# A change to a kernel

A Trainium2 kernel in raw Bass. Each change is traced through the code before it is run; then its result is given, and at the end why.

## The inputs

From the reference program:

~~~python
D_MODEL = 1024
BATCH = 1
SEQ = 512
DEPTH = 1
DEC_BATCH = 8
DEC_SEQ = 8
PAST_LEN = 2048
PAGE_SIZE = 128
SSM_WIDTH = D_MODEL // 2
SSM_GROUP = 16
SSM_GROUPS = SSM_WIDTH // SSM_GROUP
SSM_STATE = 64
DT_MIN = 0.001
DT_MAX = 0.1
SWA_HEADS = 8
SWA_KV_HEADS = 2
SWA_REP = SWA_HEADS // SWA_KV_HEADS
SWA_HEAD_DIM = 64
SWA_WIDTH = SWA_HEADS * SWA_HEAD_DIM
SWA_KV_WIDTH = SWA_KV_HEADS * SWA_HEAD_DIM
WINDOW = 128
REL_BUCKETS = 32
REL_MAX_DIST = 128
MEM_TOKENS = 256
MEM_HEADS = 4
MEM_HEAD_DIM = 128
MEM_WIDTH = MEM_HEADS * MEM_HEAD_DIM
N_BRANCHES = 3
IN_SPLITS = (SSM_WIDTH, SWA_WIDTH, SWA_KV_WIDTH, SWA_KV_WIDTH, MEM_WIDTH)
IN_COLS = sum(IN_SPLITS) + N_BRANCHES * D_MODEL
N_EXPERT_GROUPS = 4
EXPERTS_PER_GROUP = 8
N_EXPERTS = N_EXPERT_GROUPS * EXPERTS_PER_GROUP
TOP_K_IN_GROUP = 2
D_EXPERT = D_MODEL // 4
EPS = 1e-6
NEG_INF = -1e30
kernel_name = 'hybrid_s5_swa_sink_memx_hmoe_step'
~~~

The reference program's inputs, by name, type and shape:

~~~text
x_prompt: float32 [1, 512, 1024]
x_sample: float32 [8, 8, 1024]
cache_swa_k: float32 [1, 8, 128, 2, 64]
cache_swa_v: float32 [1, 8, 128, 2, 64]
state_ssm_re: float32 [1, 8, 32, 64]
state_ssm_im: float32 [1, 8, 32, 64]
cache_mem_k: float32 [1, 8, 256, 4, 128]
cache_mem_v: float32 [1, 8, 256, 4, 128]
mem_prompt: float32 [1, 256, 1024]
norm1_g: float32 [1, 1024]
w_in: float32 [1, 1024, 4864]
lam_re: float32 [1, 32, 64]
lam_im: float32 [1, 32, 64]
log_dt: float32 [1, 32]
bm_re: float32 [1, 32, 64, 16]
bm_im: float32 [1, 32, 64, 16]
cm_re: float32 [1, 32, 16, 64]
cm_im: float32 [1, 32, 16, 64]
d_skip: float32 [1, 512]
w_glu: float32 [1, 512, 512]
b_glu: float32 [1, 512]
sinks: float32 [1, 8]
rel_table: float32 [32, 8]
mem_norm_g: float32 [1, 1024]
w_mem_kv: float32 [1, 1024, 1024]
w_br_ssm: float32 [1, 512, 1024]
w_br_swa: float32 [1, 512, 1024]
w_br_mem: float32 [1, 512, 1024]
w_out: float32 [1, 1024, 1024]
norm2_g: float32 [1, 1024]
w_rg: float32 [1, 1024, 4]
b_rg: float32 [1, 4]
w_rexp: float32 [1, 1024, 32]
b_rexp: float32 [1, 32]
w_e_gate: float32 [1, 32, 1024, 256]
w_e_up: float32 [1, 32, 1024, 256]
w_e_down: float32 [1, 32, 256, 1024]
final_norm_g: float32 [1024]
~~~

## The kernel

This version passes the check below. Parts that the changes do not touch are left out, as marked.

~~~python
from contextlib import ExitStack
import concourse.bass as bass
from concourse import mybir
F32 = mybir.dt.float32
F32R = mybir.dt.float32r
U32 = mybir.dt.uint32
I32 = mybir.dt.int32
ALU = mybir.AluOpType
ACT = mybir.ActivationFunctionType
AX = mybir.AxisListType.X
P = 128
D = 1024
KT = D // P
NP_, NB, NQ = 512, 8, 8
T = NP_ + NB * NQ
TT = 5
ROWS = [128, 128, 128, 128, 64]
WROWS, WTOK = [64, 128, 128, 128, 128], [512, 0, 128, 256, 384]
# ... lines 19 to 26 left out
NE, DE = 32, 256
# ... lines 28 to 30 left out
BLK = NE + OVER
NPAIR, NPAIR_ALL = NE // 2, BLK // 2
# ... lines 33 to 42 left out
O_Z = 17408
O_O = 19712
O_H = O_Z
# ... lines 46 to 49 left out
O_RS, O_EPS, O_KTS = 30784, 30800, 30816
O_ID = 31360
# ... lines 52 to 54 left out
O_A = 34368
WORDS = 53136
REGIONS = [(0, O_TH), (O_TH, O_Z), (O_Z, O_A), (O_A, WORDS)]
# ... lines 58 to 78 left out
A_WG = O_A
# ... lines 80 to 94 left out
M_THE, M_HID, M_HT, M_YO = 26624, 27136, 27648, 28160
# ... lines 96 to 101 left out
SLOTS_E += [O_A + 14336, O_A + 16384, O_X, O_X + 2048, O_TH]
NSLOT = len(SLOTS_E)
assert max(SLOTS_E) + 2048 <= WORDS and O_X + 4096 <= O_TH
def plan_chunks():
# ... lines 106 to 114 stand in the diff
N_MAIN = 6 * NPAIR
N_CONST = 436
_at = [M_R]
def _take(n):
# ... lines 119 to 125 left out
R_SIDE = R_TM + 192
R_SEL = [O_X + 4096 + 128 * t for t in range(4)] + [R_SIDE]
assert R_SIDE + 512 <= O_A
R_NB, R_RA, R_OB, R_FL, R_OV = _take(96), _take(10), _take(10), _take(10), _take(10)
# ... lines 130 to 135 stand in the diff
    jobs = [f"u{t}" for t in range(TT)] + ["rsb"] + [f"kv{t}" for t in range(TT)] + ["kT"]
    jobs += [f"q{m}" for m in range(4)] + [f"K{i}" for i in range(8)]
    jobs += [f"VT{i}" for i in range(4)] + [f"U{i}" for i in range(4)] + [f"B{i}" for i in range(4)]
    jobs += [f"g0{d}" for d in range(8)] + [f"qm{m}" for m in range(4)] + [f"Y{i}" for i in range(4)]
    jobs += [f"g{j}" for j in range(EARLY)]
    jobs += [f"Z{i}" for i in range(4)] + [f"mm{i}" for i in range(4)] + ["kmT"]
# ... lines 142 to 163 left out
FILL = [1, 1, 1, 1, 1, 1, 1, 1, 1, 1, 2, 2, 4, 4, 4, 4]
def pieces_at(step):
    first = sum(FILL[:step])
    return PIECES[first:first + FILL[step]] if step < len(FILL) else PIECES[first:]
# ... lines 168 to 185 left out
def build(nc, small, ssm, h0, xT, x, memT, mem, wstream, wexp, bias, sbias, skT, sv, mkT, mv, cache_k, cache_v,
# ... lines 187 to 192 left out
    def regions(name, dtype):
        tensors = []
        with ExitStack() as stack:
            for i, (start, end) in enumerate(REGIONS):
                tensors.append(stack.enter_context(nc.sbuf_tensor(f"{name}{i}", [P, end - start], dtype)))
        return tensors
    sb, sr = regions("sb", F32), regions("sr", F32R)
    with ExitStack() as ctx:
        def sem(name):
            return ctx.enter_context(nc.semaphore(name))
        ps = [ctx.enter_context(nc.psum_tensor(f"ps{i}", [P, 1024], F32)) for i in range(4)]
        def view(tensors, off, dims, p0=0, pn=P):
            i = next(i for i, (_, end) in enumerate(REGIONS) if off < end) if isinstance(off, int) else 3
            start, end = REGIONS[i]
            if isinstance(off, int):
                assert off + sum(s * (n - 1) for s, n in dims if s > 0) < end
            return bass.AP(tensors[i], (off - start) + p0 * (end - start), [[end - start, pn]] + [[s, n] for s, n in dims])
        def at(off, *dims, p0=0, pn=P):
            return view(sb, off, dims, p0, pn)
        def r32(off, n):
            return view(sr, off, ((1, n),))
        def pat(i, off, *dims, p0=0, pn=P):
            return bass.AP(ps[i], p0 * 1024 + off, [[1024, pn]] + [[s, n] for s, n in dims])
        ident = at(O_ID, (1, 128))
        ps_ready = sem("ps_ready")
        ps_free = [sem(f"ps_free{i}") for i in range(4)]
        vec_step, act_step = sem("vec_step"), sem("act_step")
        w_ready = [sem(f"w_ready{i}") for i in range(RING)]
        w_used = sem("w_used")
        ld = {n: sem("ld_" + n) for n in ("small", "ssm", "const", "h0", "memT", "mem", "bias", "samp", "svn", "uc", "T",
                                          "rows", "wr", "gf")}
        ld_x4 = sem("ld_x4")
        ld_xT = [sem(f"ld_xT{i}") for i in range(4)]
        ld_row = [sem(f"ld_row{t}") for t in range(TT)]
        x_sq, consts_set, gx_ready, xn_ready = sem("x_sq"), sem("consts_set"), sem("gx_ready"), sem("xn_ready")
        rs_ready, diag_ready = sem("rs_ready"), sem("diag_ready")
        u_sb, kv_sb, kT_sb, kts_sb, q_sb = (sem(n) for n in ("u_sb", "kv_sb", "kT_sb", "kts_sb", "q_sb"))
        u_out, kvs_out, kz_out = sem("u_out"), sem("kvs_out"), sem("kz_out")
        ssm_act, ang_ready, par_ready, ssm_built = sem("ssm_act"), sem("ang_ready"), sem("par_ready"), sem("ssm_built")
        ks_sb, vt_sb, ug_sb = sem("ks_sb"), sem("vt_sb"), sem("ug_sb")
        scan, scanned = sem("scan"), sem("scanned")
        yc_sb, gelu_in, gelu_th, zc_ready, z_sb = sem("yc_sb"), sem("gelu_in"), sem("gelu_th"), sem("zc_ready"), sem("z_sb")
        qm_sb, memn, memsq, mkv_sb, kmT_sb, thg_sb, zz_ready = (sem(n) for n in (
            "qm_sb", "memn", "memsq", "mkv_sb", "kmT_sb", "thg_sb", "zz_ready"))
        qz_ready, sel_ready = sem("qz_ready"), sem("sel_ready")
        stat_ready, exp_ready, p_ready, pt_ready, o_sb = (sem(n) for n in (
            "stat_ready", "exp_ready", "p_ready", "pt_ready", "o_sb"))
        ld_kv = [sem(f"ld_kv{i}") for i in range(4)]
        gate_sb, gate_used, h_ready = sem("gate_sb"), sem("gate_used"), sem("h_ready")
        ss2, rt_ready, x2_ready, x2T_sb, gate_d, gate_e, m_onehot, oh_ready, idx_ready = (
            sem(n) for n in ("ss2", "rt_ready", "x2_ready", "x2T_sb", "gate_d", "gate_e", "m_onehot", "oh_ready", "idx_ready"))
        oh2_ready, tb2_ps, over_step, side_ready, wr_ready, rs_last, x2_gain = (
            sem(n) for n in ("oh2_ready", "tb2_ps", "over_step", "side_ready", "wr_ready", "rs_last", "x2_gain"))
        hi_ready, lo_ready, sel0_ready = sem("hi_ready"), sem("lo_ready"), sem("sel0_ready")
        xg_clear = sem("xg_clear")
        t_ready, svn_ready, up_sb, root_ready = sem("t_ready"), sem("svn_ready"), sem("up_sb"), sem("root_ready")
        k_out = [sem(f"k_out{i}") for i in range(4)]
        x2_out = [sem(f"x2_out{i}") for i in range(2)]
        ew_ready = [sem(f"ew_ready{i}") for i in range(NSLOT)]
        ew_used = sem("ew_used")
        xg_ready = [sem(f"xg_ready{i}") for i in range(2)]
        y_sent = [sem(f"y_sent{i}") for i in range(2)]
# ... lines 255 to 261 stand in the diff
            return J[job] % 4
        def filled(eng, job):
            eng.wait_ge(ps_ready, J[job] + 1)
        def free_count(job):
# ... lines 266 to 274 left out
        class Chain:
            def __init__(self, eng, step):
                self.eng, self.step, self.count, self.last = eng, step, {}, None
            def do(self, ins, to=None, value=None):
                to = self.step if to is None else to
                ins.then_inc(to, 1)
                self.count[id(to)] = self.count.get(id(to), 0) + 1
                self.last = (to, self.count[id(to)] if value is None else value)
            def free(self, ins, job):
                self.do(ins, ps_free[pair(job)], free_count(job))
            def settle(self):
                self.eng.wait_ge(*self.last)
        @block.sync
        def _(sp):
            sp.dma_start(at(O_SM, (1, N_SMALL)), small).then_inc(ld["small"], 16)
            for s in range(RING):
# ... lines 291 to 293 left out
                if s == 1:
                    for t in range(TT):
                        R = ROWS[t]
                        sp.dma_start(at(A_XR[t], (1, D), pn=R), x[t * 128:t * 128 + R, :]).then_inc(ld_row[t], 16)
                    sp.dma_start(at(A_XR[4], (1, D), p0=64, pn=64), x[512:576, :]).then_inc(ld_row[4], 16)
# ... lines 299 to 338 left out
            sp.wait_ge(xt_ps, NPAIR)
            load_gain()
            with sp.If(overflow(sp) > 0):
                for n in range(N_MAIN, len(CHUNKS)):
                    j = 2 * (CHUNKS[n][1] - NPAIR) + CHUNKS[n][3]
# ... lines 344 to 348 left out
                for s in range(2):
                    sp.wait_ge(y_sent[s], 16 * (NPAIR_ALL // 2))
            for s in range(2):
                sp.wait_ge(y_sent[s], 16 * (NPAIR // 2))
            for t in range(TT):
                R = WROWS[t]
                for k in range(2):
                    sp.dma_start(at(A_WG + t * 2048 + k * D, (1, D), pn=R),
                                 y_d[k * T + WTOK[t]:k * T + WTOK[t] + R, :]).then_inc(ld_row[t], 16)
            for t in range(TT):
                R = WROWS[t]
                sp.wait_ge(y_done, t + 1)
                sp.dma_start(out_y[WTOK[t]:WTOK[t] + R, :], at(O_H + t * D, (1, D), pn=R)).then_inc(y_st, 16)
            sp.wait_ge(y_st, 16 * TT)
        @block.tensor
        def _(pe):
# ... lines 365 to 378 left out
            def mm(*a, **kw):
                return signed(nc.tensor.matmul(*a, **kw))
            def three(out, w_hi, w_lo, x_hi, x_lo, start, stop, n=TH):
                mm(out, r32(w_hi, 128), r32(x_hi, n), start=start, stop=False)
                mm(out, r32(w_hi, 128), r32(x_lo, n), start=False, stop=False)
                return mm(out, r32(w_lo, 128), r32(x_hi, n), start=False, stop=stop)
            def turn_tile(*a):
                return signed(nc.tensor.transpose(*a))
            def columns(job, w, wstep, src, kts):
                take(job)
                p = pair(job)
                for half in range(2):
                    for kt in range(kts):
                        if job == "q0" and half == 0:
                            pe.wait_ge(xn_ready, kt + 1)
                        last = mm(pat(p, half * 512, (1, TH)), at(w + kt * wstep, (1, 128)),
                                  at(src + kt * T + half * TH, (1, TH)), start=(kt == 0), stop=(kt == kts - 1))
                return last
            def rows_of(job, off, w, wn, n, src, t, kts=KT, wstep=None, srcw=T):
                wstep = wn if wstep is None else wstep
                R = ROWS[t]
                for kt in range(kts):
                    if job == "u0" and off == 0:
                        pe.wait_ge(gx_ready, kt + 1)
                    last = mm(pat(pair(job), off, (1, n), pn=R), at(src + kt * srcw + t * 128, (1, R)),
                              at(w + kt * wstep, (1, n)), start=(kt == 0), stop=(kt == kts - 1))
                return last
            def side_by_side(job, src, ws):
                for kt in range(KT):
                    for i, (w, n) in enumerate(ws):
                        last = mm(pat(pair(job), 0, (1, n), p0=64 * i, pn=64), at(src + kt * T + 512, (1, 64)),
# ... lines 410 to 429 left out
            for t in range(TT):
                R = ROWS[t]
                last = mm(pat(pair("rsb"), t * 128, (1, R)), at(O_ONE, (1, 128), pn=R), at(O_DG + t * 128, (1, R), pn=R),
# ... lines 433 to 648 left out
            def piece(name):
# ... lines 650 to 656 left out
                if kind == "g":
                    half = "ab".index(name[-1])
# ... lines 659 to 661 left out
                    for kt in range(KT):
                        wo, xo = (n % 2) * 128 + kt * 256, kt * T + half * TH
                        if is_late(name):
                            last = three(pat(pair(name), 0, (1, TH)), wh + wo, w + wo, A_XH + xo, O_X + xo, kt == 0, kt == KT - 1)
                        else:
                            last = mm(pat(pair(name), 0, (1, TH)), at(w + wo, (1, 128)), at(O_X + xo, (1, TH)),
# ... lines 668 to 672 left out
                else:
# ... lines 674 to 678 left out
                    for half in range(2):
                        for kt in range(4):
                            wo, xo = (n % 4) * 512 + kt * 128, kt * T + half * TH
                            last = three(pat(pair(name), half * 512, (1, TH)), wh + wo, w + wo,
# ... lines 683 to 708 left out
            def turn_norm(t):
                R = WROWS[t]
                pe.wait_ge(h_ready, 4 * (t + 1))
                take(f"x2T{t}")
                for kt in range(KT):
                    last = turn_tile(pat(pair(f"x2T{t}"), kt * 128, (1, R)),
                                     at(O_H + t * D + kt * 128, (1, 128), pn=R), at(O_ID, (1, R), pn=R))
                last.then_inc(ps_ready, 1)
            def logits(t):
                R = WROWS[t]
# ... lines 719 to 722 left out
                for kt in range(KT):
                    last = mm(pat(pair(f"lg{t}"), 0, (1, 40), pn=R), at(M_X2T + (t % 2) * 1024 + kt * 128, (1, R)),
                              at(M_WR + kt * 40, (1, 40)), start=(kt == 0), stop=(kt == KT - 1))
                last.then_inc(ps_ready, 1)
            def ranks(t):
                R = WROWS[t]
# ... lines 729 to 731 left out
                last = mm(dst, at(R_TRI, (1, R), pn=R), at(R_M + t * 32, (1, 32), pn=R), start=True, stop=(t == 0))
                if t:
                    last = mm(dst, at(O_ONE, (1, R)), at(R_MC + (t - 1) * 32, (1, 32)), start=False, stop=True)
                last.then_inc(ps_ready, 1)
            def table(t):
                R = WROWS[t]
                pe.wait_ge(oh_ready, t + 1)
                take(f"tb{t}")
                for x in range(2):
                    for k in range(2):
                        last = mm(pat(pair(f"tb{t}"), 0, (1, 2 * NPAIR), p0=RB * x, pn=RB),
                                  at(R_RH + (t % 2) * 128 + k * RB, (1, RB), pn=R),
                                  at(R_EV + (t % 2) * 128 + k * 32 + x, (64, 2), (2, NPAIR), pn=R),
# ... lines 745 to 770 left out
            def first_rows(t):
                R = WROWS[t]
# ... lines 773 to 775 left out
                for kt in range(KT):
                    last = mm(pat(pair("xs"), kt * 128, (1, 128)), at(O_H + t * D + kt * 128, (1, 128), pn=R),
# ... lines 778 to 791 left out
            mm(pat(pair("cnt"), 0, (1, 32)), at(O_ONE, (1, 128)), at(R_MC + (TT - 1) * 32, (1, 32)),
# ... lines 793 to 799 left out
            def turn_rows(i):
                pe.wait_ge(xg_ready[i % 2], 16 * ((i + 1) // 2))
                wait_pos(pe, xT_sb, i)
                for kt in range(KT):
                    last = turn_tile(pat(0, kt * 128, (1, 128)), at(M_XG + (i % 2) * 1024 + kt * 128, (1, 128)), ident)
                last.then_inc(xt_ps, 1)
            def gate_up(i, h):
# ... lines 807 to 809 left out
                w = [weights_of(("gu", i, h, x)) for x in range(2)]
                for kt in range(4 * h, 4 * h + 4):
                    for x in range(2):
                        last = mm(pat(1, (i % 2) * 512, (1, 512), p0=RB * x, pn=RB),
# ... lines 814 to 820 left out
            def turn_hidden(i):
                pe.wait_ge(hid_ready, i + 1)
                wait_pos(pe, hT_sb, i)
                for c in range(2):
                    last = turn_tile(pat(2, c * 128, (1, 128)), at(M_HID + (i % 2) * 256 + c * 128, (1, 128)), ident)
                last.then_inc(hT_ps, 1)
            def down(i):
                pe.wait_ge(hT_sb, i + 1)
                wait_pos(pe, y_copied, i)
                w = [weights_of(("d", i, 0, x)) for x in range(2)]
                for half in range(2):
                    for c in range(2):
                        for x in range(2):
                            last = mm(pat(3, half * 512, (1, 512), p0=RB * x, pn=RB),
                                      at(M_HT + (i % 2) * 256 + c * 128 + RB * x, (1, RB)),
# ... lines 836 to 852 stand in the diff
                pe.wait_ge(ps_free[i], last_job // 4 + 1)
            def pairs(i0, i1):
                if i0:
# ... lines 856 to 862 stand in the diff
                pe.wait_ge(oh2_ready, 1)
                for x in range(2):
                    for n in range(10):
                        R = WROWS[n % TT]
# ... lines 867 to 873 stand in the diff
            fn = nc.scalar.activation
            for i in range(4):
                act.dma_start(at(O_XG + i * 2 * T, (1, 2 * T)), xT[:, i * 2 * T:(i + 1) * 2 * T]).then_inc(ld_xT[i], 16)
            act.dma_start(at(O_TH, (1, 2048)), ssm).then_inc(ld["ssm"], 16)
# ... lines 878 to 884 left out
            for t in range(TT):
                R = ROWS[t]
                act.wait_ge(ld_row[t], 16 if t < TT - 1 else 32)
# ... lines 888 to 890 left out
            fn(at(O_RS, (1, TT)), at(O_RS, (1, TT)), ACT.Sqrt, scale=1.0 / D, bias=at(O_EPS, (1, 1))).then_inc(root_ready, 1)
            def copy_out(job, dst, src, to, **kw):
                filled(act, job)
                c.free(fn(dst, src, ACT.Copy, **kw), job)
                act.wait_ge(*c.last)
                act.sem_inc(to, 1)
            def copy_sides(job, dst, n, to):
                filled(act, job)
                for i in range(2):
                    ins = fn(at(dst + i * n, (1, n), pn=64), pat(pair(job), 0, (1, n), p0=64 * i, pn=64), ACT.Copy,
                             scale=at(O_RS + 4, (1, 1), p0=64 * i, pn=64))
# ... lines 902 to 905 left out
                act.sem_inc(to, 1)
            act.wait_ge(rs_ready, 1)
            for t in range(TT - 1):
                R = ROWS[t]
                copy_out(f"u{t}", at(A_US + t * 512, (1, 512), pn=R), pat(pair(f"u{t}"), 0, (1, 512), pn=R), u_sb,
                         scale=at(O_RS + t, (1, 1), pn=R))
            copy_sides("u4", A_US + 4 * 512, 256, u_sb)
            for t in range(TT - 1):
                R = ROWS[t]
                copy_out(f"kv{t}", at(O_KV + t * 256, (1, 256), pn=R), pat(pair(f"kv{t}"), 0, (1, 256), pn=R), kv_sb,
                         scale=at(O_RS + t, (1, 1), pn=R))
            copy_sides("kv4", O_KV + 4 * 256, 128, kv_sb)
            copy_out("kT", at(O_KT, (1, T)), pat(pair("kT"), 0, (1, T)), kT_sb)
            for side in range(2):
                fn(at(O_KTS, (1, NP_), p0=64 * side, pn=64), at(O_KT, (1, NP_), p0=64 - 64 * side, pn=64), ACT.Copy)\
# ... lines 921 to 928 left out
            for d in range(8):
                filled(act, f"g0{d}")
                c.free(fn(at(O_TH + d * T, (TH, 2), (1, TH)), pat(pair(f"g0{d}"), 0, (512, 2), (1, TH)), ACT.Tanh, scale=0.5),
# ... lines 932 to 938 left out
            def early_gate(j):
                job = f"g{j}"
                filled(act, job)
                c.free(fn(at(O_UG + j * T, (TH, 2), (1, TH)), pat(pair(job), 0, (512, 2), (1, TH)), ACT.Tanh, scale=0.5), job)
            for i in range(4):
# ... lines 944 to 946 left out
                fn(at(A_GL + (i % 2) * 1024, (1, 1024), pn=NC), at(A_GL + (i % 2) * 1024, (1, 1024), pn=NC), ACT.Tanh,
                   scale=0.7978845608028654).then_inc(gelu_th, 1)
# ... lines 949 to 951 left out
            act.sem_inc(gate_sb, EARLY)
            for i in range(4):
                filled(act, f"Z{i}")
                for half in range(2):
                    ins = fn(at(O_Z + i * T + half * 4, (1, 4), (L, NC)), pat(pair(f"Z{i}"), half * 512, (NC, 4), (1, NC)),
                             ACT.Copy, scale=0.5)
                    if half:
# ... lines 959 to 962 left out
                act.sem_inc(z_sb, 1)
# ... lines 964 to 968 left out
            fn(at(O_RS + 8, (1, 2)), at(O_RS + 8, (1, 2)), ACT.Sqrt, scale=1.0 / D, bias=at(O_EPS, (1, 1))).then_inc(root_ready, 1)
            act.wait_ge(rs_ready, 2)
            for i in range(4):
                filled(act, f"mm{i}")
                c.do(fn(at(A_MKV + i * 256, (1, 256)), pat(pair(f"mm{i}"), 0, (1, 256)), ACT.Copy, scale=at(O_RS + 8, (1, 1))))
                copy_out(f"mm{i}", at(A_MKV + 1024 + i * 256, (1, 256)), pat(pair(f"mm{i}"), 512, (1, 256)), mkv_sb,
                         scale=at(O_RS + 9, (1, 1)))
            copy_out("kmT", at(A_KMT, (1, 1024)), pat(pair("kmT"), 0, (1, 1024)), kmT_sb)
            act.wait_ge(par_ready, 1)
            for m in range(4):
                filled(act, f"G{m}")
                c.free(fn(at(A_THG + m * T, (TH, 2), (1, TH)), pat(pair(f"G{m}"), 0, (512, 2), (1, TH)), ACT.Tanh, scale=0.5,
                          bias=at(O_SM + S_BG + m, (1, 1))), f"G{m}")
            act.wait_ge(*c.last)
            act.sem_inc(thg_sb, 1)
            def stat(n, k):
                return O_SM + S_ST + (n % 2) * 28 + 4 * k
            def exponentials(n):
# ... lines 987 to 997 left out
                else:
                    for m in range(4 if kind == "m" else 1):
                        ins = fn(at(sc + m * 256, (1, 256)), pat(pair(f"S{n}"), m * 256, (1, 256)), ACT.Exp, scale=MEM_SCALE,
# ... lines 1001 to 1004 left out
            def turned(n):
# ... lines 1006 to 1010 left out
                if kind == "ws":
                    c.do(fn(at(pt, (1, 512)), pat(p, 0, (1, 512)), ACT.Copy))
                    ins = fn(at(pt + 512, (1, 512), pn=8), pat(p, 512, (1, 512), pn=8), ACT.Copy)
                else:
                    w = 256 if kind == "ms" else (512 if kind == "w" and a == 0 else 1024)
                    ins = fn(at(pt, (1, w)), pat(p, 0, (1, w)), ACT.Copy)
                c.free(ins, f"T{n}")
                act.wait_ge(*c.last)
                act.sem_inc(pt_ready, 1)
            def output(n):
# ... lines 1021 to 1023 left out
                if kind == "w":
                    ins = fn(at(O_O + 2 * b * T + a * 128, (T, 2), (1, 128)), pat(p, 0, (128, 2), (1, 128)), ACT.Copy)
                elif kind == "m":
                    ins = fn(at(O_O + 2304 + a * 128, (T, 4), (1, 128)), pat(p, 0, (128, 4), (1, 128)), ACT.Copy)
                c.free(ins, f"O{n}")
                act.wait_ge(*c.last)
                act.sem_inc(o_sb, 1)
            def rotated(n):
# ... lines 1032 to 1037 left out
                for kv in range(2):
                    for side in range(2):
                        ins = fn(at(O_O + 2 * kv * T + 512, (NQ, NB), (T, 2), (1, NQ), p0=64 * side, pn=64),
                                 pat(pair(f"R{n}"), 8 * side, (32, NB), (16, 2), (1, NQ), p0=64 * kv, pn=64), ACT.Copy)
# ... lines 1042 to 1045 left out
                act.sem_inc(o_sb, 1)
            def gate_half(name):
                j, half = int(name[1:-1]), "ab".index(name[-1])
# ... lines 1049 to 1051 left out
                c.free(fn(at(gate_slot(j) + half * TH, (1, TH)), pat(pair(name), 0, (1, TH)), ACT.Tanh, scale=0.5), name)
                if half:
                    act.wait_ge(*c.last)
                    act.sem_inc(gate_sb, 1)
            def high_weights(block):
                b = block_index(block)
                act.wait_ge(w_ready[b % RING], 16 * (b // RING + 1))
                fn(r32(HI_AT[block], 2048), at(raw_at(b), (1, WB)), ACT.Copy).then_inc(hi_ready, 1)
            def high(dst, src, n):
                fn(r32(dst, n), at(src, (1, n)), ACT.Copy).then_inc(hi_ready, 1)
# ... lines 1062 to 1121 left out
            def copy_x2T(t):
                R = WROWS[t]
# ... lines 1124 to 1127 left out
            def shift(b):
                filled(act, f"w{b}0")
                fn(at(R_SIDE + b * 128, (1, 256), pn=64), pat(pair(f"w{b}0"), 0, (1, 256), p0=64, pn=64), ACT.Copy)\
                    .then_inc(side_ready, 1)
            for t in range(TT):
                R = WROWS[t]
# ... lines 1134 to 1142 left out
                fn(at(M_JUNK, (1, D), pn=R), at(O_H + t * D, (1, D), pn=R), ACT.Square, accum_out=ss).then_inc(ss2, 1)
                act.wait_ge(ss2, t + 1)
                fn(ss, ss, ACT.Sqrt, scale=1.0 / D, bias=at(O_EPS, (1, 1), pn=R)).then_inc(rt_ready, 1)
            act.wait_ge(rs_last, 1)
            act.wait_ge(x2_gain, 1)
            last = at(M_X2, (1, D), pn=WROWS[4])
            fn(last, last, ACT.Copy, scale=at(R_SS + 4, (1, 1), pn=WROWS[4])).then_inc(x2_ready, 1)
# ... lines 1150 to 1152 left out
            def rows_turned(i):
                act.wait_ge(xt_ps, i + 1)
                wait_pos(act, gu_ps, i - 1)
                fn(at(M_XGT + (i % 2) * 1024, (1, 1024)), pat(0, 0, (1, 1024)), ACT.Copy).then_inc(xT_sb, 1)
            def hidden_turned(i):
                act.wait_ge(hT_ps, i + 1)
                wait_pos(act, y_ps, i - 1)
                fn(at(M_HT + (i % 2) * 256, (1, 256)), pat(2, 0, (1, 256)), ACT.Copy).then_inc(hT_sb, 1)
            def gate(i):
                act.wait_ge(gu_ps, i + 1)
                wait_pos(act, hid_ready, i - 1)
                fn(at(M_THE + (i % 2) * 256, (1, 256)), pat(1, (i % 2) * 512, (1, 256)), ACT.Tanh, scale=0.5)\
                    .then_inc(th_ready, 1)
            def pairs(i0, i1):
                if i0:
                    rows_turned(i0)
                for i in range(i0, i1):
                    if i > i0:
                        hidden_turned(i - 1)
                    gate(i)
                    if i < i1 - 1:
# ... lines 1174 to 1187 stand in the diff
                act.wait_ge(y_sum, t + 1)
# ... lines 1189 to 1196 stand in the diff
            v = nc.vector
            def sm(k, n=32, p0=0, pn=P):
                return at(O_SM + S_T + 32 * k, (1, n), p0=p0, pn=pn)
            def op(ins, settle=True):
                c.do(ins)
                if settle:
                    c.settle()
# ... lines 1204 to 1227 left out
            c.settle()
# ... lines 1229 to 1233 left out
            c.settle()
            dve.sem_inc(diag_ready, 1)
# ... lines 1236 to 1273 left out
            c.settle()
# ... lines 1275 to 1280 left out
            c.settle()
            dve.sem_inc(xn_ready, 1)
# ... lines 1283 to 1299 left out
            for hf in range(2):
# ... lines 1301 to 1312 left out
                c.settle()
            filled(dve, "kv4")
            for hf in range(2):
# ... lines 1316 to 1326 left out
                c.settle()
# ... lines 1328 to 1330 left out
            for i in range(8):
# ... lines 1332 to 1338 left out
                c.settle()
                dve.sem_inc(ks_sb, 1)
# ... lines 1341 to 1356 left out
            dve.sem_inc(par_ready, 1)
# ... lines 1358 to 1368 left out
            c.settle()
# ... lines 1370 to 1400 left out
            dve.sem_inc(scanned, 1)
# ... lines 1402 to 1485 left out
            def select(n):
# ... lines 1487 to 1490 left out
                if UNITS[n][0] == "ws":
# ... lines 1492 to 1495 left out
                    dve.sem_inc(sel_ready, 1)
# ... lines 1497 to 1511 left out
            dve.sem_inc(qz_ready, 1)
# ... lines 1513 to 1585 left out
            def add_h(b, t):
                R, job = WROWS[t], f"w{b}{t}"
# ... lines 1588 to 1590 left out
                h = at(O_H + t * D + b * 256, (1, 256), pn=R)
                c.free(v.scalar_tensor_tensor(h, pat(pair(job), 0, (1, 256), pn=R), 0.5, h, ALU.mult, ALU.add), job)
                c.settle()
                dve.sem_inc(h_ready, 1)
            def add_sides(b):
                job = f"w{b}0"
                h = [at(O_H + (b + i) * 256, (1, 256), pn=64) for i in range(2)]
# ... lines 1598 to 1603 left out
                c.settle()
                dve.sem_inc(h_ready, 2)
            def inverse_norm(t):
                ss = at(R_SS + t, (1, 1), pn=WROWS[t])
                dve.wait_ge(rt_ready, t + 1)
                c.do(v.reciprocal(ss, ss), rs_last if t == TT - 1 else None)
                c.settle()
            def norm(t):
                R = WROWS[t]
# ... lines 1613 to 1621 left out
                c.do(v.scalar_tensor_tensor(at(M_X2 + (t % 2) * 1024, (1, D), pn=R), at(O_H + t * D, (1, D), pn=R),
                                            at(R_SS + t, (1, 1), pn=R), at(M_G2, (1, D), pn=R), ALU.mult, ALU.mult), x2_ready)
            def choose(t):
                R, lg, gm, ix = WROWS[t], R_LG + 40 * t, R_GM + 8 * t, R_IX + 8 * t
# ... lines 1626 to 1629 left out
                c.settle()
# ... lines 1631 to 1644 left out
                c.settle()
# ... lines 1646 to 1653 left out
            def place_rows(t):
                R, mk = WROWS[t], R_MK + 32 * t
# ... lines 1656 to 1658 left out
                c.settle()
                op(v.tensor_reduce(at(R_RA + t, (n5, 2), pn=R), at(R_TM, (32, 2), (1, 32), pn=R), AX, ALU.add))
                c.do(v.tensor_tensor(at(R_RH + (t % 2) * 128, (RB, 2), (1, RB), pn=R), at(R_ROW, (0, 2), (1, RB), pn=R),
                                     at(R_RA + t, (n5, 2), (0, RB), pn=R), ALU.is_equal), oh_ready)
            def select_first(t):
                R, mk, sel, tmp = WROWS[t], R_MK + 32 * t, R_SEL[t], R_SIDE + 128
                c.settle()
                for k in range(2):
                    op(v.scalar_tensor_tensor(at((sel, tmp)[k], (RB, 2), (1, RB), pn=R),
                                              at(R_RH + (t % 2) * 128 + k * RB, (0, 2), (1, RB), pn=R), at(R_SS + t, (1, 1), pn=R),
# ... lines 1669 to 1671 left out
            def first_turned():
# ... lines 1673 to 1675 left out
                c.settle()
                dve.sem_inc(xt_ps, 1)
                dve.sem_inc(xT_sb, 1)
            def add_table(t):
# ... lines 1680 to 1685 left out
                else:
                    c.free(v.scalar_tensor_tensor(at(M_IDX, (128, 2), (1, NPAIR)).bitcast(U32), pat(pair(f"tb{t}"), 0, (16, 2), (1, 16)),
                                                  -1.0, at(R_TB, (16, 2), (1, 16)), ALU.mult, ALU.add), f"tb{t}")
                c.settle()
# ... lines 1690 to 1720 left out
            dve.sem_inc(idx_ready, 1)
# ... lines 1722 to 1724 left out
            c.settle()
# ... lines 1726 to 1728 left out
            c.settle()
# ... lines 1730 to 1743 left out
            op(v.tensor_reduce(at(R_W0, (1, n5)), at(R_GE, (4, n5), (1, 4)), AX, ALU.add), False)
            op(v.tensor_scalar(at(R_W1, (1, n5)), at(R_ED, (1, n5)), 1.0, None, ALU.add))
            op(v.tensor_tensor(at(R_W0, (1, n5)), at(R_W0, (1, n5)), at(R_W1, (1, n5)), ALU.mult))
            op(v.reciprocal(at(R_W0, (1, n5)), at(R_W0, (1, n5))))
            op(v.tensor_scalar(at(R_W0, (1, n5)), at(R_W0, (1, n5)), 0.5, None, ALU.mult))
            op(v.tensor_tensor(at(R_W1, (1, n5)), at(R_W0, (1, n5)), at(R_ED, (1, n5)), ALU.mult))
            def hidden(i):
                dve.wait_ge(th_ready, i + 1)
                g, u = pat(1, (i % 2) * 512, (1, 256)), pat(1, (i % 2) * 512 + 256, (1, 256))
                th, hid = at(M_THE + (i % 2) * 256, (1, 256)), at(M_HID + (i % 2) * 256, (1, 256))
                v.scalar_tensor_tensor(th, th, 1.0, g, ALU.add, ALU.mult).then_inc(t_ready, 1)
                dve.wait_ge(t_ready, i + 1)
                wait_pos(dve, hT_ps, i - 1)
                v.tensor_tensor(hid, th, u, ALU.mult).then_inc(hid_ready, 1)
# ... lines 1758 to 1771 stand in the diff
            with dve.If(overflow(dve) > 0):
                ra, ob, fl, ov = (at(o, (1, 10)) for o in (R_RA, R_OB, R_FL, R_OV))
                op(v.tensor_tensor(at(R_TM, (32, 10), (1, 32)), at(R_MK, (32, 10), (1, 32)), at(ovo, (0, 10), (1, 32)), ALU.mult))
# ... lines 1775 to 1787 left out
                numbers(R_TB, NPAIR, OVER // 2)
                pairs(NPAIR, NPAIR_ALL)
                dve.wait_ge(ld["gf"], 32)
            c = main
            def combine(t):
# ... lines 1793 to 1803 stand in the diff
                h = at(O_H + t * D, (1, D), pn=R)
                ss = at(R_SS + 8 + t, (1, 1), pn=R)
                dve.wait_ge(rootf, t + 1)
                if t == 0:
                    dve.wait_ge(ld["gf"], 16)
# ... lines 1809 to 1818 stand in the diff
            def store(dst, src):
                pool.dma_start(dst, src).then_inc(out_st, 16)
                stores[0] += 1
            pool.wait_ge(consts_set, 3)
# ... lines 1823 to 1873 left out
            for t in range(TT):
                R = WROWS[t]
                filled(pool, ("p7", "p7", "p7", "p7", "p15")[t])
                pool.dma_start(at(O_H + t * D, (1, D), pn=R), x[WTOK[t]:WTOK[t] + R, :])\
# ... lines 1878 to 1882 left out
            for t in range(TT):
                R = WROWS[t]
                if t == TT - 1:
# ... lines 1886 to 1888 left out
                    nc.gpsimd.tensor_tensor(at(M_X2, (1, D), pn=R), at(O_H + t * D, (1, D), pn=R), at(M_G2, (1, D), pn=R),
# ... lines 1890 to 1898 left out
            def gather(i):
                wait_pos(pool, xt_ps, i - 1)
                pool.indirect_dma_start(
                    out=at(M_XG + (i % 2) * 1024, (1, D)), out_offset=None, in_=x2_d[:, :],
                    in_offset=bass.IndirectOffsetOnAxis(at(M_IDX + 128 + i, (1, 1)).bitcast(U32), 0),
# ... lines 1904 to 1909 stand in the diff
                    bounds_check=PAIRS - 1, oob_is_err=False).then_inc(y_sent[i % 2], 16)
            def pairs(i0, i1):
                if i0:
                    gather(i0)
                gather(i0 + 1)
                for i in range(i0, i1):
                    if i + 2 < i1:
                        gather(i + 2)
                    if i > i0:
                        scatter(i - 1)
                scatter(i1 - 1)
                for s in range(2):
                    pool.wait_ge(y_sent[s], 16 * (i1 // 2))
            pairs(0, NPAIR)
            with pool.If(overflow(pool) > 0):
# ... lines 1925 to 1935 stand in the diff
    return w.reshape(-1, P, w.shape[1]).transpose(1, 0, 2).reshape(P, -1)
def kernel(**inputs):
    import numpy as np
    import concourse.bacc as bacc
# ... lines 1940 to 1960 left out
    at = np.cumsum([0, 512, 512, 256, 512])
# ... lines 1962 to 1980 left out
    gu = cat([a["w_e_gate"][0], a["w_e_up"][0]], axis=2).reshape(NE, KT, P, 2 * DE).transpose(0, 2, 1, 3).reshape(NE, P, -1)
    dn = a["w_e_down"][0].reshape(NE, 2, P, D).transpose(0, 2, 1, 3).reshape(NE, P, -1)
    wexp = cat([gu, dn], axis=2)
# ... lines 1984 to 2028 left out
~~~

## The check

Each version is built for the chip and then run in the instruction-level simulator with its race detector on. The run must end, and the outputs must be finite and agree with the reference within bounds. A version can fail by a data race, a semaphore race, a deadlock, NaN or inf, wrong values, a read of memory that it has not written, or a refusal by the build. The simulator fills memory that was never written with NaN and refuses most reads of bytes that still belong to an earlier tile.

## Change 1, to the kernel above

~~~diff
--- before.py
+++ after.py
@@ -106,9 +106,8 @@
     chunks = []
     for first, end in ((0, NPAIR), (NPAIR, NPAIR_ALL)):
         for i in range(first, end + 1):
-            gate_up = [("gu", i, h, x) for h in range(2) for x in range(2)] if i < end else []
-            down = [("d", i - 1, 0, x) for x in range(2)] if i > first else []
-            chunks += down + gate_up if i == end - 1 else gate_up + down
+            chunks += [("gu", i, h, x) for h in range(2) for x in range(2)] if i < end else []
+            chunks += [("d", i - 1, 0, x) for x in range(2)] if i > first else []
     return chunks
 CHUNKS = plan_chunks()
 CHUNK_AT = {name: n for n, name in enumerate(CHUNKS)}
@@ -130,6 +129,8 @@
 R_W0, R_W1, R_SS = _take(TT), _take(TT), _take(16)
 R_RH, R_EV, R_TB = _take(256), _take(256), _take(64)
 R_BV, R_CNT = R_LG, R_TM
+R_DG = R_RH
+PE_TILES = {4: 0, 2: 2, 3: 1}
 assert 10 * OVER <= 40 * TT
 assert _at[0] <= O_Z
 def plan_jobs():
@@ -255,7 +256,7 @@
         xt_ps, xT_sb, gu_ps, th_ready, hid_ready, hT_ps, hT_sb, y_ps, y_copied = (
             sem(n) for n in ("xt_ps", "xT_sb", "gu_ps", "th_ready", "hid_ready", "hT_ps", "hT_sb", "y_ps", "y_copied"))
         ssf, rootf, y_sum, y_done, y_st = (sem(n) for n in ("ssf", "rootf", "y_sum", "y_done", "y_st"))
-        row_weighted, h_first = sem("row_weighted"), sem("h_first")
+        more_ps, y_rest, diag_w = sem("more_ps"), sem("y_rest"), sem("diag_w")
         out_st = sem("out_st")
         block = ctx.enter_context(nc.Block())
         def pair(job):
@@ -836,17 +837,20 @@
                                       at(w[x] + c * 1024 + half * 512, (1, 512)), start=(c == 0), stop=(c == 1))
                 last.then_inc(y_ps, 1)
                 owed.append((ew_used, 2))
+            def own_rows(t):
+                for half in range(2):
+                    mm(pat(PE_TILES[t], half * 512, (1, 512)), ident, at(O_H + t * D + half * 512, (1, 512)), start=True, stop=False)
             def body(i, first, last):
-                if last:
-                    turn_hidden(i - 1)
-                    down(i - 1)
                 gate_up(i, 0)
-                if not first and not last:
+                if not first:
                     turn_hidden(i - 1)
                 gate_up(i, 1)
                 if not last:
                     turn_rows(i + 1)
-                if not first and not last:
+                else:
+                    own_rows(4)
+                    turn_hidden(i)
+                if not first:
                     down(i - 1)
             for i in range(4):
                 last_job = max(j for j in J.values() if j % 4 == i)
@@ -856,7 +860,6 @@
                     turn_rows(i0)
                 for i in range(i0, i1):
                     body(i, first=(i == i0), last=(i == i1 - 1))
-                turn_hidden(i1 - 1)
                 down(i1 - 1)
             pairs(0, NPAIR)
             with pe.If(overflow(pe) > 0):
@@ -867,7 +870,18 @@
                         last = mm(pat(2, 512, (1, OVER // 2), p0=RB * x, pn=RB), at(R_TM + n * RB, (1, RB), pn=R),
                                   at(R_BV + n * OVER + x, (2, OVER // 2), pn=R), start=(n == 0), stop=(n == 9))
                 last.then_inc(tb2_ps, 1)
+                pe.wait_ge(y_rest, 1)
                 pairs(NPAIR, NPAIR_ALL)
+            pe.wait_ge(ld_row[0], 32)
+            for t in (2, 3):
+                own_rows(t)
+            pe.wait_ge(diag_w, 1)
+            for t in (2, 3, 4):
+                pe.wait_ge(ld_row[t], 48 if t < TT - 1 else 64)
+                for half in range(2):
+                    last = mm(pat(PE_TILES[t], half * 512, (1, 512)), at(R_DG + (t - 2) * 128, (1, 128)),
+                              at(A_WG + t * 2048 + half * 512, (1, 512)), start=False, stop=True)
+                last.then_inc(more_ps, 1)
         @block.scalar
         def _(act):
             c = Chain(act, act_step)
@@ -1174,14 +1188,12 @@
                         rows_turned(i + 1)
                 hidden_turned(i1 - 1)
             pairs(0, NPAIR)
+            act.wait_ge(y_ps, NPAIR)
+            act.wait_ge(y_sent[1], 16 * (NPAIR // 2 - 1))
+            fn(at(M_YO + 1536, (1, 512)), pat(3, 512, (1, 512)), ACT.Copy).then_inc(y_rest, 1)
             with act.If(overflow(act) > 0):
                 pairs(NPAIR, NPAIR_ALL)
-            def first_weight(t):
-                R, y = WROWS[t], at(A_WG + t * 2048, (1, D), pn=WROWS[t])
-                act.wait_ge(ld_row[t], 48 if t < TT - 1 else 64)
-                fn(y, y, ACT.Copy, scale=at(R_W0 + t, (1, 1), pn=R)).then_inc(row_weighted, 1)
             fn(at(R_SS + 15, (1, 1)), at(O_EPS, (1, 1)), ACT.Sqrt)
-            first_weight(1)
             for t in range(TT):
                 R = WROWS[t]
                 ss = at(R_SS + 8 + t, (1, 1), pn=R)
@@ -1189,8 +1201,6 @@
                 fn(at(M_JUNK, (1, D), pn=R), at(O_H + t * D, (1, D), pn=R), ACT.Square, accum_out=ss).then_inc(ssf, 1)
                 act.wait_ge(ssf, t + 1)
                 fn(ss, ss, ACT.Sqrt, scale=1.0 / D, bias=at(O_EPS, (1, 1), pn=R)).then_inc(rootf, 1)
-                for late in ((2, 3), (4,), (), (), ())[t]:
-                    first_weight(late)
         @block.vector
         def _(dve):
             c = Chain(dve, vec_step)
@@ -1758,14 +1768,20 @@
             def result(i):
                 dve.wait_ge(y_ps, i + 1)
                 wait_pos(dve, y_sent[i % 2], 16 * (i // 2))
-                v.tensor_copy(at(M_YO + (i % 2) * 1024, (1, 1024)), pat(3, 0, (1, 1024))).then_inc(y_copied, 1)
+                n = 512 if i == NPAIR - 1 else 1024
+                v.tensor_copy(at(M_YO + (i % 2) * 1024, (1, n)), pat(3, 0, (1, n))).then_inc(y_copied, 1)
+            def weight_diagonals():
+                for t in (2, 3, 4):
+                    c.do(v.tensor_scalar(at(R_DG + (t - 2) * 128, (1, 128)), ident, at(R_W0 + t, (1, 1)), None, ALU.mult))
+                c.settle()
+                dve.sem_inc(diag_w, 1)
             def pairs(i0, i1):
                 for i in range(i0, i1):
-                    if i == i1 - 1:
+                    hidden(i)
+                    if i > i0:
                         result(i - 1)
-                    hidden(i)
-                    if i0 < i < i1 - 1:
-                        result(i - 1)
+                    if i == NPAIR - 4:
+                        weight_diagonals()
                 result(i1 - 1)
             pairs(0, NPAIR)
             main, c = c, Chain(dve, over_step)
@@ -1793,11 +1809,13 @@
                 R = WROWS[t]
                 h = at(O_H + t * D, (1, D), pn=R)
                 dve.wait_ge(ld_row[t], 48 if t < TT - 1 else 64)
-                if t == 0:
-                    op(v.scalar_tensor_tensor(h, at(A_WG, (1, D), pn=R), at(R_W0, (1, 1), pn=R), h, ALU.mult, ALU.add))
+                if t not in PE_TILES:
+                    op(v.scalar_tensor_tensor(h, at(A_WG + t * 2048, (1, D), pn=R), at(R_W0 + t, (1, 1), pn=R), h, ALU.mult, ALU.add))
+                    rest = h
                 else:
-                    dve.wait_ge(h_first, t)
-                c.do(v.scalar_tensor_tensor(h, at(A_WG + t * 2048 + D, (1, D), pn=R), at(R_W1 + t, (1, 1), pn=R), h,
+                    dve.wait_ge(more_ps, t - 1)
+                    rest = pat(PE_TILES[t], 0, (1, D), pn=R)
+                c.do(v.scalar_tensor_tensor(h, at(A_WG + t * 2048 + D, (1, D), pn=R), at(R_W1 + t, (1, 1), pn=R), rest,
                                             ALU.mult, ALU.add), y_sum)
             def finish(t):
                 R = WROWS[t]
@@ -1809,10 +1827,15 @@
                 op(v.reciprocal(ss, ss))
                 c.do(v.scalar_tensor_tensor(h, h, ss, at(M_GF, (1, D), pn=R), ALU.mult, ALU.mult), y_done)
             combine(0)
-            for t in range(TT):
-                if t + 1 < TT:
-                    combine(t + 1)
-                finish(t)
+            combine(1)
+            finish(0)
+            finish(1)
+            combine(2)
+            combine(3)
+            finish(2)
+            combine(4)
+            finish(3)
+            finish(4)
         @block.gpsimd
         def _(pool):
             stores = [0]
@@ -1904,6 +1927,8 @@
                     bounds_check=T - 1, oob_is_err=False).then_inc(xg_ready[i % 2], 16)
             def scatter(i):
                 pool.wait_ge(y_copied, i + 1)
+                if i == NPAIR - 1:
+                    pool.wait_ge(y_rest, 1)
                 pool.indirect_dma_start(
                     out=y_d[:, :], out_offset=bass.IndirectOffsetOnAxis(at(M_IDX + i, (1, 1)).bitcast(U32), 0),
                     in_=at(M_YO + (i % 2) * 1024, (1, D)), in_offset=None,
@@ -1925,11 +1950,6 @@
                 pool.wait_ge(idx_ready, 3)
                 pool.wait_ge(ld["gf"], 16)
                 pairs(NPAIR, NPAIR_ALL)
-            for t in range(1, TT):
-                R = WROWS[t]
-                h = at(O_H + t * D, (1, D), pn=R)
-                pool.wait_ge(row_weighted, t)
-                nc.gpsimd.tensor_tensor(h, h, at(A_WG + t * 2048, (1, D), pn=R), ALU.add).then_inc(h_first, 1)
             pool.wait_ge(out_st, 16 * stores[0])
 def columns_block(w, cols):
     w = w[:, cols]
~~~

### Trace

1. The hunks, in diff order.
 - `plan_chunks`: every pair lists `gu` of i, then `d` of i-1.
 - Constants: `R_DG = R_RH` and `PE_TILES = {4: 0, 2: 2, 3: 1}`.
 - Semaphores: `row_weighted` and `h_first` go; `more_ps`, `y_rest` and `diag_w` come.
 - PE: `own_rows`, a reordered `body`, a `y_rest` wait in the overflow branch, and a tail that accumulates h plus weighted rows in ps[2], ps[1] and ps[0].
 - ACT: copies the upper half of ps[3] for pair 15; `first_weight` goes.
 - DVE: `result` copies 512 words for pair 15; adds `weight_diagonals`, a new `pairs` order, `combine` reading PSUM, and a new combine/finish order.
 - Pool: `scatter(15)` waits on `y_rest`; its add loop goes.

2. Do weight chunks still meet their users? `body(0)` uses gu 0, halves 0 and 1. `body(7)` uses gu 7 half 0, gu 7 half 1, then d 6. `body(15)` uses gu 15, then d 14, and the call after the loop uses d 15. The list gives gu 7, d 6 and finally gu 15, d 14, d 15. `turn_hidden` takes no chunk. The orders agree.

3. Does the last trip deadlock? PE runs `gate_up(15,0)`, `turn_hidden(14)`, `gate_up(15,1)`, `own_rows(4)`, `turn_hidden(15)`, `down(14)`, `down(15)`.
 - `turn_hidden(15)` needs `hid_ready` 16. DVE now runs `hidden(15)` before `result(14)`, and it needs only `th_ready` 16 and an earlier `hT_ps`.
 - ACT runs `hidden_turned(14)`, then `gate(15)`, neither of which needs `down(14)`.
 - `hidden_turned(15)` waits through `wait_pos(act, y_ps, i - 1)`, so `y_ps` 14, which is `down(13)` from the trip before.
 - `result(14)` follows `down(14)` and needs `y_sent[0]` at 16*7 = 112, the scatters 0 to 12. `down(15)` then gets `y_copied` 15.
 No cycle appears.

4. Is ps[0] free for `own_rows(4)`? Its last earlier user is `turn_rows(15)`, read by ACT's `rows_turned(15)` into `M_XGT`. `gate_up(15, ...)` consumes that copy; its wait line is among 807 to 809, left out, but its data come from `xT_sb`. After trip 15 no main-path transpose uses ps[0]. In the overflow branch `turn_rows` overwrites it and its last `body` calls `own_rows(4)` again with `start=True`; that branch is not judged here. Each half is one 2 KiB bank, and the Trainium skill's PSUM page says `first_mm` clears the output's bank only, so the halves do not disturb each other.

5. Is ps[2] or ps[1] still being read when the tail writes it? ps[2] is read by `hidden_turned(15)`, and `down(15)` waits `hT_sb` 16. ps[1] is read by ACT's `gate(15)` and DVE's `hidden(15)`; `turn_hidden(15)` waits `hid_ready` 16, which follows both. Both tiles are free by queue order.

6. Pair 15's split copy. `result(15)` reads ps[3] 0..511 into `M_YO` 1024..1535; ACT reads 512..1023 into 1536..2047. These are separate banks and separate words. ACT waits `y_ps` 16 and `y_sent[1]` at 16*7 = 112, the scatters 1 to 13. Scatter 15 cannot have been issued, since it waits `y_rest`, so that count has one meaning. The overflow branch waits `y_rest` on PE before reusing ps[3].

7. Who writes `R_DG`, and is it large enough? Three diagonals take 384 words. `R_RH, R_EV, R_TB = _take(256), _take(256), _take(64)` gives 576 from `R_RH` if `_take` is a plain bump; its body is left out. The earlier readers are `table` matmuls, whose results DVE consumed in `add_table`. `R_W0` is settled by `op` before `pairs`. The diagonals are written at i = 12, settled, then `diag_w` rises to 1, and PE waits `diag_w` 1. The reads are ordered.

8. Arithmetic. `WROWS[2..4]` are 128, so full-height operands are right. ident times h, plus diag(W0) times the first y row, plus W1 times the second in DVE gives the old sum. One PSUM tensor input per DVE instruction is legal. PE's in-order `more_ps` 1, 2, 3 matches `t - 1`, and DVE overwrites h only after it.

9. The finish order. `y_sum` rises in order 0 to 4 while ACT takes t in order. `finish(t)` waits `rootf` t+1; finish 2 comes after combine 3, and ACT needs only combine 2. SP's `y_done` also rises 0 to 4. With the Pool adder gone, no printed line waits on `h_first` or `row_weighted`.

10. The weight releases. `owed.append((ew_used, 2))` after the last `down` now meets further matmuls after the If. `signed` is left out. Main-path SP loads no longer depend on that late count, and no printed line shows a harm.

11. What does `pe.wait_ge(ld_row[0], 32)` mean? `ld_row[0]` receives 16 from the x load. Later SP issues, for t = 0, k = 0 and k = 1, two loads back to back, both with `.then_inc(ld_row[0], 16)` and nothing between them. The total is 48, which DVE awaits with `48 if t < TT - 1`. The new value 32 lies between.

12. Which increment reaches 32? The k = 0 load can reach it, or the k = 1 load, or a mixture of engine shares. The Trainium skill's DMA page states that completion is not FIFO per issuing engine, and that two DMAs in flight sharing one semaphore can fill each other's count. SP queue order therefore does not settle it.

13. Does any data rest on that wait? `own_rows(2)` and `own_rows(3)` read `O_H` and `ident`, not the y rows, and steps 4 and 5 found the banks free. The later `ld_row[2]` 48, `ld_row[3]` 48 and `ld_row[4]` 64 are full totals. So the values do not depend on which load met it, but the wait is still one that different unordered increments can satisfy. By contrast, `ld_row[4]` at 32 early is a full total of two x loads, and slot semaphores such as `y_sent[1]` have one increment outstanding at their intermediate waits.

14. Weighing. On the main path, data paths, banks, chunk order and liveness close on the printed lines. The remaining defect is the intermediate wait at 32 with two loads in flight on one semaphore, present on every run since SP issues both unconditionally. The doubt is whether the detector orders same-queue DMA increments or ignores a wait that protects nothing. The forecast is a semaphore race at that line, with moderate confidence. If it passes, the riskiest access is `own_rows(4)` into ps[0], ordered by `gate_up(15)`'s need for `xT_sb`.

Verdict before the run: it fails with a semaphore race (chance of passing: 38 in 100).

### Result

The version failed with a semaphore race.

~~~text
SemaphoreRace: PE (I-5601) waits for semaphore $131 ld_row0 >= 32, which can be met by SP (I-1305) (incremented it to 32) and also by SP (I-1306) (incremented it to 48): on hardware the wait may pass after either.
~~~

## Trying a fix

Steps 11 and 12 of the trace found this: `ld_row0` is `ld_row[0]`, I-1305 and I-1306 are the SP loads k = 0 and k = 1, and 32 is PE's wait. A repair must count both loads, so 48, the total `combine(0)` awaits; no other printed wait slips alike.

~~~diff
--- before.py
+++ after.py
@@ -873,5 +873,5 @@
                 pe.wait_ge(y_rest, 1)
                 pairs(NPAIR, NPAIR_ALL)
-            pe.wait_ge(ld_row[0], 32)
+            pe.wait_ge(ld_row[0], 48)
             for t in (2, 3):
                 own_rows(t)
~~~

The message gives 48 as the value after the second load, so a wait for 48 needs every increment of `ld_row[0]` and no order between the loads matters. No deadlock follows: SP issues both loads after the `y_sent` totals, which need only `down(15)` and the copies, not PE's tail. The remaining risk is a second fault hidden behind this one, such as an overlap of `R_DG` or a count in the left-out `signed`; it weighs modestly. Chance of passing: 84 in 100.

The patched version passed the check.

The run confirms that 48, the full total, leaves `ld_row0` no ambiguous increment; it does not test the overflow path apart, and the patched version was not run on a chip. The patch removes the ambiguous wait, which guarded no data; `own_rows(2)` and `own_rows(3)` now start only after both t = 0 loads have landed, where the old wait could pass after one. "A repair must count both loads" is too strong: by the printed lines, dropping the wait would also remove the fault, though that was not run. "need only `down(15)` and the copies" omits Pool's scatters.

## Why change 1 failed

The deciding rule comes from the message: a wait may not be one that either of two unordered increments can meet. The Trainium skill's DMA page supports it: two DMAs in flight on one semaphore can fill each other's count. The two loads also stand in the kernel before the change. There the printed waits for them are 48, or 64 for t = 4, the full totals, and no printed PE wait takes a value between.

On a chip the wait could pass early, but `own_rows` reads only `O_H` and `ident`, and the y rows are read after the full 48 or 64. So the printed lines show no harm; not run.

The trace in hindsight. The forecast of the trace was right, by the right cause: steps 11 to 13 decided it.

Step 3 is false in "it needs only `th_ready` 16 and an earlier `hT_ps`": `hidden(15)` also waits `t_ready` 16, raised by its own first instruction, so no cycle follows. Step 7 is incomplete in "The earlier readers are `table` matmuls": DVE's `select_first` also reads `R_RH`, but DVE settles those reads before it writes the diagonals, so no fault follows.

The doubt in step 14 is settled: the detector neither orders the two SP increments nor excuses a wait that protects no data.

Step 4 rested partly on left-out lines of `gate_up`, step 7 on the left-out body of `_take`, and step 10 on the left-out `signed`. Step 10's remark that SP loads no longer depend on the late count was a guess. The trace named no second fault, and the patched version, with that one number changed, showed none.

To carry over. When a change adds a wait on a DMA semaphore, list every load that increments it and check that each load the waited value does not count is ordered after the wait or after the loads that it counts. This holds even where the wait guards no data.
